# A change to a kernel

A Trainium2 kernel in raw Bass for eight cores. Each change is traced through the code before it is run; then its result is given, and at the end why.

## The inputs

From the reference program:

~~~python
D_MODEL = 1024
BATCH = 32
SEQ = 2048
DEPTH = 1
HEAD_DIM = 64
ROPE_THETA = 10000.0
BAND_BLOCK = 128
A_Q_HEADS = 8
A_KV_HEADS = 2
A_REP = A_Q_HEADS // A_KV_HEADS
A_WINDOW = 128
B_Q_HEADS = 8
B_KV_HEADS = 2
B_REP = B_Q_HEADS // B_KV_HEADS
CMP_BLOCK = 32
CMP_STRIDE = 16
CMP_HIDDEN = 256
SLC_BLOCK = 64
SLC_TOP_N = 16
B_WINDOW = 512
FFN_HIDDEN = ((-(-8 * D_MODEL // 3) + 255) // 256) * 256
ALPHA = (2 * DEPTH) ** 0.25
BETA = (8 * DEPTH) ** -0.25
LN_EPS = 1e-5
NEG = -1e30
BIG = 1e9
A_Q = A_Q_HEADS * HEAD_DIM
A_KV = A_KV_HEADS * HEAD_DIM
B_Q = B_Q_HEADS * HEAD_DIM
B_KV = B_KV_HEADS * HEAD_DIM
N_NSA_GATES = 3 * B_Q_HEADS
SPLIT_SIZES = (A_Q, A_KV, A_KV, B_Q, B_KV, B_KV, B_KV, B_KV, B_KV, B_KV, N_NSA_GATES, 2 * D_MODEL)
D_IN = A_Q + 2 * A_KV + B_Q + 6 * B_KV + N_NSA_GATES + 2 * D_MODEL
kernel_name = "hybrid_swa_sink_nsa_gated_deepnorm"
def setup_inputs(seed: int = 0) -> dict:
    key = jax.random.key(seed)
    ks = jax.random.split(key, 24)
    L = DEPTH
    def nrm(k, shape, scale):
        return jax.random.normal(k, shape, jnp.float32) * scale
    fan_c = CMP_BLOCK * HEAD_DIM
    return {
        "x": nrm(ks[0], (BATCH, SEQ, D_MODEL), 1.0),
        "w_in": nrm(ks[1], (L, D_MODEL, D_IN), D_MODEL ** -0.5),
        "sinks": nrm(ks[2], (L, A_Q_HEADS), 0.5),
        "cmp_pe_k": nrm(ks[3], (L, CMP_BLOCK, HEAD_DIM), 0.1),
        "cmp_w1_k": nrm(ks[4], (L, fan_c, CMP_HIDDEN), fan_c ** -0.5),
        "cmp_b1_k": nrm(ks[5], (L, CMP_HIDDEN), 0.01),
        "cmp_w2_k": nrm(ks[6], (L, CMP_HIDDEN, HEAD_DIM), CMP_HIDDEN ** -0.5),
        "cmp_pe_v": nrm(ks[7], (L, CMP_BLOCK, HEAD_DIM), 0.1),
        "cmp_w1_v": nrm(ks[8], (L, fan_c, CMP_HIDDEN), fan_c ** -0.5),
        "cmp_b1_v": nrm(ks[9], (L, CMP_HIDDEN), 0.01),
        "cmp_w2_v": nrm(ks[10], (L, CMP_HIDDEN, HEAD_DIM), CMP_HIDDEN ** -0.5),
        "w_proj_a": nrm(ks[11], (L, A_Q, D_MODEL), A_Q ** -0.5),
        "w_proj_b": nrm(ks[12], (L, B_Q, D_MODEL), B_Q ** -0.5),
        "w_out": nrm(ks[13], (L, D_MODEL, D_MODEL), BETA * D_MODEL ** -0.5),
        "ln1_g": 1.0 + nrm(ks[14], (L, D_MODEL), 0.01),
        "ln1_b": nrm(ks[15], (L, D_MODEL), 0.01),
        "w_gate": nrm(ks[16], (L, D_MODEL, FFN_HIDDEN), D_MODEL ** -0.5),
        "w_up": nrm(ks[17], (L, D_MODEL, FFN_HIDDEN), D_MODEL ** -0.5),
        "w_down": nrm(ks[18], (L, FFN_HIDDEN, D_MODEL), BETA * FFN_HIDDEN ** -0.5),
        "ln2_g": 1.0 + nrm(ks[19], (L, D_MODEL), 0.01),
        "ln2_b": nrm(ks[20], (L, D_MODEL), 0.01),
    }
~~~

## The kernel

This version passes the check below. Parts that the changes do not touch are left out, as marked.

~~~python
import numpy as np
from contextlib import ExitStack
import concourse.bass as bass
import concourse.mybir as mybir
from concourse.bass_utils import run_bass_kernel_spmd
F32 = mybir.dt.float32
BF16 = mybir.dt.bfloat16
AF = mybir.ActivationFunctionType
ALU = mybir.AluOpType
D = 1024
S = 2048
NT = 16
DH = 64
FFN = 2816
NHC = 22
ALPHA = 2.0 ** 0.25
# ... lines 17 to 31 left out
    own, old = k[None, :], k[None, :]
# ... lines 33 to 56 left out
    half = DH // 2
# ... lines 58 to 61 left out
    rope = np.stack([np.concatenate([cos] * 4, axis=0), np.concatenate([sin] * 4, axis=0)], axis=1)
    c["rope"] = np.ascontiguousarray(rope.reshape(128, 2, 4, 512).transpose(2, 0, 1, 3))
    tt = (np.arange(8, NT)[None, :, None] * 128 + np.arange(128)[:, None, None])
# ... lines 65 to 96 left out
    for nm in ("qa", "qn"):
# ... lines 98 to 117 left out
    for kv in ("k", "v"):
        w1 = np.asarray(inp["cmp_w1_" + kv][0], np.float32)
# ... lines 120 to 127 left out
    for nm in ("ln1_g", "ln1_b", "ln2_g", "ln2_b"):
        out[nm] = np.ascontiguousarray(np.broadcast_to(np.asarray(inp[nm][0], np.float32)[None, :], (128, D)))
    return out
W_KC, W_VC, W_K1, W_KW, W_QA, W_QB, W_GM, W_P, W_G, W_U = 0, 1, 2, 4, 5, 9, 13, 29, 37, 59
# ... lines 132 to 159 left out
M_ACT = 133120
# ... lines 161 to 164 left out
M_PT = 163520
# ... lines 166 to 169 left out
M_OT = 178176
M_YT = 194560
M_WOUT = 202752
M_ROPE1 = 219136
class Sem:
    def __init__(self, handle, known):
        self.handle = handle
        self.known = known
        self.n = 0
        self.marks = {}
    def mark(self, *key, by=1):
        self.n += by
        self.marks[key] = self.n
        return by
    def at(self, *key):
        if self.known is None:
            return 0
        return self.known[key]
class Engine:
    def __init__(self, queue):
        self.q = queue
        self.passed = {}
    def wait_ge(self, sem, value):
        if value > self.passed.get(id(sem), 0):
            self.q.wait_ge(sem.handle, value)
            self.passed[id(sem)] = value
def bf(ap):
    return ap.bitcast(BF16)
def block_units(c, g):
    q0 = 4 * c
# ... lines 200 to 205 stand in the diff
        lo = max(0, qt - 4)
# ... lines 207 to 210 left out
        units.append(("w", g, qt, qt))
# ... lines 212 to 223 stand in the diff
        self.fresh, self.last_head = [], False
class Plan:
    RINGS = {"z": 2, "t": 3, "o": 4, "row": 3}
    LAG = {"pe": 0.25, "act": 0.15, "dve": 0.12, "pool": 0.12}
    def __init__(self):
        self.pe = []
        self.table = {"act": [], "dve": [], "pool": [], "sp": []}
        self.bank = {}
        self.before = {}
        self.user = [None] * 8
        self.first = [None] * 8
        self.count = {r: 0 for r in self.RINGS}
        self.t_user = []
        self.row_user = []
        self.rset, self.set_of, self.o_of, self.z_of = [], {}, {}, {}
        self.w_block = []
        self.w_of = {}
        self.w_last = []
        self.w_seen = {}
        self.w_first = []
        self.units = []
# ... lines 245 to 250 left out
        self.pair_of = {u: i // 2 for i, u in enumerate(self.units)}
# ... lines 252 to 276 stand in the diff
        self.w_first.append(block not in self.w_seen)
        self.w_seen.setdefault(block, j)
        if j >= 6:
            self.task("sp", ("w", j), ("w", j), 0.1, [("pe", self.w_last[j - 6])], 1, 3.0)
        else:
            self.done["w", j] = 0.0
        self.w_last.append(items[-1])
        for it in items:
            self.w_of.setdefault(it, []).append(j)
    def t_slot(self, user):
        tj = self.take("t")
# ... lines 288 to 292 left out
    def kv(self, kv, tc):
        it = ("kv", kv, tc)
        self.dense(it, 1.75)
        self.task("act", ("kcl", kv, tc), ("kcl", kv, tc), 1.5, [("pe", it)] + ([("kcl", kv, tc - 1)] if tc else []), 1)
# ... lines 297 to 301 left out
        kind, k, tc = self.rset[n]
        kw = kind == "kw"
        tj, room = self.t_slot(("ro", n, h))
# ... lines 305 to 311 left out
    def rope_set(self, kind, k, tc):
        n = len(self.rset)
        self.rset.append((kind, k, tc))
        self.set_of[kind, k, tc] = n
        a, b = ("r", n, 0), ("r", n, 1)
        self.dense(a, 1.75, (), 2)
        u = self.rope_use(kind, tc)
        first = [("rope table", u)]
        if kind == "kw":
            self.half(n, 0, first + [("pe", a)])
            return
        self.dense(b, 1.75, (), 2)
        if kind == "q" and k >= 2:
            for h in range(2):
                zi = self.take("z")
                self.z_of[n, h] = zi
                self.task("act", ("zq", n, h, zi), ("zq", n, h), 0.59, [("pe", (a, b)[h])] +
                          ([("qd", zi - 2)] if zi >= 2 else []) + ([("zq", n, 0)] if h else []), 1)
                self.task("sp", ("qd", n, h, zi), ("qd", zi), 0.35, [("zq", n, h)] + self.query_score("c", k - 2, tc), 1, 2.0)
            first.append(("zq", n, 1))
        self.half(n, 0, first + [("pe", b)])
        self.half(n, 1, [("rope", n, 0)])
# ... lines 334 to 354 left out
    def merge(self, c, fc):
# ... lines 356 to 358 left out
        tj, room = self.t_slot(("y", c, fc))
# ... lines 360 to 368 left out
        self.task("pool", ("y", c, fc, tj), ("y", c, fc), 1.3, [("tm", c, fc, 1)] + ([("pe", ("c2", 4 * c - 1, 1))] if c else []), 1)
# ... lines 370 to 385 stand in the diff
        for hf in range(2):
# ... lines 387 to 400 left out
        tj, room = self.t_slot(("act", p, hc))
# ... lines 402 to 408 left out
    def down(self, tt):
        ri = self.row_user.index(("hrow", tt))
        for ch in range(2):
            it = ("dn", tt, ch)
            self.dense(it, 4.75)
            self.task("dve", ("pre2", tt, ch, ri), ("pre", 2, tt, ch), 0.72, [("pe", it), ("hrow", tt)], 1)
        self.norm(2, tt, ri)
        self.task("sp", ("out", tt, ri), ("out", tt), 0.1, [("addb", 2, tt)], 2, 3.0)
# ... lines 417 to 422 left out
    def attention(self):
        runs = 0
        for i, pair in enumerate(self.pairs):
# ... lines 426 to 430 left out
            for u in pair:
# ... lines 432 to 456 left out
                if kind == "c":
# ... lines 458 to 466 stand in the diff
            self.lane["P"].append(p)
    def stage(self, k, g, qt):
        kind = "a" if k == "stA" else "s"
        b = self.order_b(g, qt, 2)
        after = [("pe", ("S", self.pair_of[kind, b[0], b[1], b[1]]))] if b else []
# ... lines 472 to 480 left out
        after = [("pe", ("P", pair))] + ([("acc", "s") + b] if b else [])
        old = self.order_b(g, qt, 1)
# ... lines 483 to 507 left out
    def out_turn(self, a, g, qt, mark):
        it = ("otr", a, g, qt)
        c = qt // 4
        after = [mark]
        if c >= 2:
            after.append(("pe", ("p", c - 2, 7, 1)))
        if c == 1:
            after.append(("pe", ("v", NT - 1)))
# ... lines 516 to 551 stand in the diff
                    if c >= 1:
                        for f in range(6, 8):
                            self.merge(c - 1, f)
# ... lines 555 to 583 stand in the diff
            self.use(W_K1 + h, [("r", n, h)])
# ... lines 585 to 600 stand in the diff
    def release(self, item):
        k = item[0]
        if k == "kv":
            return ("kcl",) + item[1:]
        if k == "r":
            return ("rope", item[1], 0 if self.rset[item[1]][0] == "kw" else 1)
        if k in ("v", "kcmp", "cva"):
            return item
        if k == "c1":
            return ("gx",) + item[1:]
        if k == "g":
            return ("tg",) + item[1:]
        if k == "p":
            return ("tm",) + item[1:]
        if k in ("c2", "dn"):
            return ("pre", 1 if k == "c2" else 2) + item[1:]
        if k == "htr":
            return ("hT",) + item[1:]
        if k in ("otr", "aug"):
            return ("tr", item)
        if k == "S":
            return ("exp", item[1])
        if k == "gu":
            return ("act" if item[4] else "silu",) + item[1:4]
        if item[1] == "a":
            return ("da",) + item[2:]
        if item[1] == "c":
# ... lines 628 to 642 stand in the diff
        if p.place == "S":
            a = 2 * (p.item[1] % 2)
# ... lines 645 to 651 stand in the diff
        old = min(free, key=lambda b: self.claimed[b])
        return [(p.item, old)]
    def choose(self, t):
        ended = ("pe", ("P", len(self.pairs) - 1)) in self.done
        head = {k: (v[0] if v else None) for k, v in self.lane.items()}
        fits = {}
        for k, p in head.items():
            if p is None or p.open:
                continue
# ... lines 661 to 668 stand in the diff
            if p.open:
# ... lines 670 to 680 left out
        return next((k,) + fits[k] for k in order if k in fits)
# ... lines 682 to 688 stand in the diff
            return True
        n0, n1 = self.bounds[at], self.bounds[at + 1]
        return (self.size[at] - self.left[at]) * (n1 - n0) < self.size[at] * (self.spot - n0)
    def run(self):
# ... lines 693 to 719 left out
        while events:
# ... lines 721 to 731 left out
            for e in self.tasks:
                while free[e] <= t + 1e-9 and ready[e]:
# ... lines 734 to 740 stand in the diff
            if free["pe"] <= t + 1e-9:
                got = self.choose(t)
                if got is not None:
# ... lines 744 to 752 stand in the diff
                    if t - since > 1e-6:
# ... lines 754 to 765 left out
        assert not left, (left[:6], self.lane["D"][:1] and (self.lane["D"][0].item, self.lane["D"][0].open))
# ... lines 767 to 821 stand in the diff
        "p_dense", "p_score", "p_pv",
        "a_const", "a_z", "a_kc", "a_v", "a_gx", "a_gs", "a_kcmp", "a_exp", "a_tg", "a_hbf", "a_hT", "a_silu",
        "v_const", "v_step", "v_start", "v_cb", "v_gel", "v_h1", "v_t", "v_cva", "v_stage", "v_otok", "v_acc", "v_tmp",
# ... lines 825 to 830 stand in the diff
    def __init__(self, nseq, known):
        self.nseq = nseq
        self.known = known
        self.nc = bass.Bass("TRN2", target_bir_lowering=False, dynamic_dma_scratch_size=2048)
        nc = self.nc
        self.dr = {}
        for nm, shp in CONST_SPECS + WEIGHT_SPECS:
            self.dr[nm] = nc.dram_tensor(nm, list(shp), F32, kind="ExternalInput").ap()
        self.dr["x"] = nc.dram_tensor("x", [nseq, S, D], F32, kind="ExternalInput").ap()
        self.dr["xt"] = nc.dram_tensor("xt", [nseq, D, S], F32, kind="ExternalInput").ap()
        self.dr["out"] = nc.dram_tensor("out", [nseq, S, D], F32, kind="ExternalOutput").ap()
        for nm, shp in (("wblk", [N_BLK, 128, 8, 128]), ("wv", [128, 8, 408]), ("wout", [128, 8, D]), ("wd", [128, NHC, D]),
                        ("w1k", [128, 16, 256]), ("w1v", [128, 16, 256])):
            self.dr[nm + "_b"] = nc.dram_tensor(nm + "_b", shp, BF16, kind="Internal").ap()
        self.dr["h"] = nc.dram_tensor("h_rows", [nseq, S, D], F32, kind="Internal").ap()
        self.plan = Plan()
        self.begun = set()
        self.n_w = len(self.plan.w_block)
    def counts(self):
        return {name: sem.marks for name, sem in self.sems.items()}
    def at(self, name, off, shape, dt):
        return self.nc.alloc_sbuf_tensor_at(name, list(shape), dt, offset=self.base + off)
    def build(self):
        nc = self.nc
        with ExitStack() as es:
            E = es.enter_context
# ... lines 857 to 869 left out
            self.pair = [E(nc.psum_tensor("bpair%d" % i, [128, 1024], F32)) for i in range(4)]
# ... lines 871 to 875 left out
            for nm in names:
                self.sems[nm] = Sem(E(nc.semaphore(nm)), None if self.known is None else self.known[nm])
# ... lines 878 to 884 left out
    def place(self):
        at = self.at
        self.xT = at("xT", M_XT, [128, 8, S], BF16)
# ... lines 888 to 894 left out
        self.rows = [at("row%d" % i, M_ROWS + 4096 * i, [128, D], F32) for i in range(3)]
        self.hbf = [at("hbf%d" % i, M_HBF + 2048 * i, [128, D], BF16) for i in range(2)]
        self.ln = [at("lng", M_LN, [128, D], F32), at("lnb", M_LN + 4096, [128, D], F32)]
        self.tt = [at("t%d" % i, M_T + 4096 * i, [128, 2, 512], F32) for i in range(3)]
        self.zq = [at("zq%d" % i, M_ZQ + 1024 * i, [128, 512], BF16) for i in range(2)]
        self.ro = [at("ro%d" % i, M_O + 1024 * i, [128, 512], BF16) for i in range(4)]
        self.rope = [at("rope%d" % i, (M_ROPE0, M_ROPE1)[i], [128, 2, 512], F32) for i in range(2)]
# ... lines 902 to 908 left out
        self.wv = at("wv", M_OT + 8192, [128, 8, 408], BF16)
# ... lines 910 to 913 left out
# ... lines 914 to 925 stand in the diff
            for d, step in rows:
                if 0 <= sq + d < self.nseq:
                    step_fn(eng, sq + d, step)
# ... lines 929 to 933 left out
    def tslot(self, sq, tj):
        return self.tt[self.slot(sq, tj, len(self.plan.t_user), 3)]
    def wait_t_free(self, eng, sq, tj):
# ... lines 937 to 940 left out
        user = self.plan.t_user[b[1]]
        if user[0] == "ro":
            eng.wait_ge(s["g_ro"], s["g_ro"].at(b[0], user[1], user[2]))
        elif user[0] == "y":
            eng.wait_ge(s["g_y"], s["g_y"].at(b[0], user[1], user[2]))
        else:
            eng.wait_ge(s["v_act"], s["v_act"].at(b[0], user[1], user[2], 1))
    def pe_bank_free(self, pe, sq, item):
# ... lines 949 to 955 stand in the diff
                pe.wait_ge(s["a_kc"], s["a_kc"].at(q, it[1], it[2]))
            elif k == "r":
                pe.wait_ge(s["v_t"], s["v_t"].at(q, it[1], 0 if self.plan.rset[it[1]][0] == "kw" else 1))
# ... lines 959 to 990 left out
    def pool_program(self):
        pool = Engine(self.nc.gpsimd)
        self.pool_constants(pool)
# ... lines 994 to 1003 stand in the diff
# ... lines 1004 to 1010 left out
    def pool_block(self, pool, sq, j):
        s = self.sems
        if sq > 0 or not self.plan.w_first[j]:
            return
        if (sq, j, "pool") in self.begun:
            return
        self.begun.add((sq, j, "pool"))
        self.wait_block_free(pool, sq, j)
        d = s["d_wc%d" % (j % 6)]
        self.nc.gpsimd.dma_start(out=self.wr[j % 6][:], in_=self.dr["wblk"][self.plan.w_block[j]]).then_inc(
            d.handle, d.mark(sq, j, by=16))
# ... lines 1022 to 1030 left out
    def pool_input(self, pool, sq, c):
        s = self.sems
        if (sq, c, "x") in self.begun:
            return
        self.begun.add((sq, c, "x"))
        if sq > 0:
            pool.wait_ge(s["p_dense"], s["p_dense"].at(sq - 1, ("gu", c // 2, NHC - 1, 1, 1)))
        src = self.dr["xt"][sq].rearrange("(k p) t -> p k t", p=128)
        d = s["d_xT%d" % c]
# ... lines 1040 to 1046 stand in the diff
        if k == "w":
# ... lines 1048 to 1058 left out
        elif k == "eblk":
            if sq > 0:
                pool.wait_ge(s["p_dense"], s["p_dense"].at(sq - 1, self.last_down(sq - 1)))
            for i in range(2):
                g.dma_start(out=self.Ksl[64:96, i, :], in_=dr["eblk"]).then_inc(s["d_eblk"].handle, s["d_eblk"].mark(sq, by=16))
# ... lines 1064 to 1072 stand in the diff
                self.wait_down_region(pool, sq)
                g.dma_start(out=self.Wd[:, 2 * i:2 * i + 2, :], in_=dr["wd"][:, 2 * i:2 * i + 2, :]).then_inc(
# ... lines 1075 to 1079 left out
        elif k == "y":
            c, fc, tj = step[1:]
# ... lines 1082 to 1096 left out
    def wait_down_region(self, eng, sq):
        s = self.sems
# ... lines 1099 to 1105 stand in the diff
        s, g = self.sems, self.nc.gpsimd
        t = self.tslot(sq, tj)
        o = self.ro[oi % 4]
        pool.wait_ge(s["v_t"], s["v_t"].at(sq, n, h))
# ... lines 1110 to 1146 left out
    def sp_program(self):
        dr, s, q = self.dr, self.sems, self.nc.sync
        sp = Engine(q)
        for dst, src in ((self.sel_bias[:], "sel_bias"), (self.b1[:, 0:2], "b1k"), (self.b1[:, 2:4], "b1v"),
                         (self.esink[:], "sinks")):
            q.dma_start(out=dst, in_=dr[src]).then_inc(s["d_const_sp"].handle, s["d_const_sp"].mark("all", by=16))
        self.walk(sp, self.sp_step, self.plan.table["sp"])
# ... lines 1154 to 1159 stand in the diff
        dr, s, q = self.dr, self.sems, self.nc.sync
# ... lines 1161 to 1171 left out
        elif k == "ws":
            if sq == 0:
# ... lines 1174 to 1176 left out
                q.dma_start(out=dr["wblk_b"][self.plan.w_block[j]], in_=self.wr[j % 6][:]).then_inc(
# ... lines 1178 to 1180 left out
            self.sp_rope_table(sp, sq, step[1])
# ... lines 1182 to 1205 stand in the diff
                sp.wait_ge(s["d_store"], s["d_store"].at("wout"))
                q.dma_start(out=self.Wout[:], in_=dr["wout_b"]).then_inc(s["d_wout"].handle, s["d_wout"].mark(sq, by=16))
# ... lines 1208 to 1218 left out
        elif k == "wsd":
            if sq == 0:
                i = step[1]
                if i == 10:
                    sp.wait_ge(s["d_cast_wd"], s["d_cast_wd"].at(sq, i))
                    q.dma_start(out=dr["wd_b"], in_=self.Wd[:]).then_inc(s["d_store"].handle, s["d_store"].mark("wd", by=16))
        elif k == "lnw":
            ln = step[1]
# ... lines 1227 to 1233 stand in the diff
        elif k == "qd":
# ... lines 1235 to 1237 left out
        elif k in ("xrow", "hrow"):
            tt, ri = step[1:]
# ... lines 1240 to 1254 left out
        else:
            tt, ri = step[1:]
            ln, what, dst = (1, "xrow", dr["h"]) if k == "hst" else (2, "hrow", dr["out"])
            i = self.slot(sq, ri, 32, 3)
            d = s["d_st%d" % i]
            sp.wait_ge(s["v_row"], s["v_row"].at(sq, ln, tt))
            q.dma_start(out=dst[sq, tt * 128:(tt + 1) * 128, :], in_=self.rows[i][:]).then_inc(
                d.handle, d.mark(sq, what, tt, by=16))
            d.marks[("out", i)] = d.n
    def sp_rope_table(self, sp, sq, u):
        s = self.sems
# ... lines 1266 to 1277 stand in the diff
        if q >= 0:
# ... lines 1279 to 1282 left out
        kind, k, tc = self.plan.rset[n]
# ... lines 1284 to 1290 left out
    def sp_rotated(self, sp, sq, n, h, oi):
        s, q = self.sems, self.nc.sync
        kind, k, tc = self.plan.rset[n]
# ... lines 1294 to 1311 left out
        else:
            self.wait_queries_read(sp, sq, "sw", k - 2, tc)
            for j in range(4):
                q.dma_start(out=self.QB[k - 2][32 * h:32 * h + 32, j, :], in_=o[32 * j:32 * j + 32, :]).then_inc(
                    d.handle, d.mark(sq, oi, by=16))
# ... lines 1317 to 1330 stand in the diff
        if part == 0:
            self.pe_bank_free(pe, sq, it)
        n0, n1 = 8 * part // parts, 8 * (part + 1) // parts
        bank = self.bank[self.plan.bank[it]]
# ... lines 1335 to 1389 left out
        elif k == "dn":
            tt, ch = it[1:]
            d = s["d_cast_wd" if sq == 0 else "d_wd"]
# ... lines 1393 to 1399 stand in the diff
            i = t.transpose(bf(bank)[0:96, 0:128], self.selb[:, 0:96], self.ident[:])
# ... lines 1401 to 1438 left out
        for j, (kind, g, qt, kt) in enumerate(self.plan.pairs[i_]):
# ... lines 1440 to 1489 left out
        for j, (kind, g, qt, kt) in enumerate(self.plan.pairs[i_]):
# ... lines 1491 to 1616 left out
    def dve_run(self, dve, sq, step):
# ... lines 1618 to 1625 stand in the diff
        elif k == "rope":
# ... lines 1627 to 1632 left out
                v.tensor_tensor(out=self.cbias[:, j:j + 1], in0=self.bank[self.plan.bank["c1", kv, hc]][:, 256:257],
                                in1=self.b1[:, j:j + 1], op=ALU.add).then_inc(s["v_cb"].handle, s["v_cb"].mark(kv, hc))
# ... lines 1635 to 1654 left out
        elif k in ("stA", "stB"):
# ... lines 1656 to 1673 left out
        elif k in ("pre", "pre2"):
# ... lines 1675 to 1698 left out
        elif k == "addb":
            ln, tt, ri = step[1:]
# ... lines 1701 to 1703 left out
            v.scalar_tensor_tensor(out=x[:], in0=x[:], scalar=self.stats(ln, tt)[:, 15:16], in1=self.ln[1][:], op0=ALU.mult,
                                   op1=ALU.add).then_inc(s["v_row"].handle, s["v_row"].mark(sq, ln, tt))
        else:
            p, hc, tc, tj = step[1:]
            if (p, hc, tc) == (0, 0, 0):
# ... lines 1709 to 1716 stand in the diff
        kind, k, tc = self.plan.rset[n]
# ... lines 1718 to 1755 left out
        for kind, j, kt, src in (("s", 0, qt, self.Ksl), ("w", 4, qt, self.Kwa), ("w", 8, qt - 4, self.Kwa)):
# ... lines 1757 to 1862 left out
def build_program(nseq=SEQ_PER_CORE):
    first = Program(nseq, None)
# ... lines 1865 to 1886 left out
~~~

## The check

Each version is built for the chip and then run in the instruction-level simulator with its race detector on. The run must end, and the outputs must be finite and agree with the reference within bounds. A version can fail by a data race, a semaphore race, a deadlock, NaN or inf, wrong values, a read of memory that it has not written, or a refusal by the build. The simulator fills memory that was never written with NaN and refuses most reads of bytes that still belong to an earlier tile. The race detector takes semaphore waits and drains, with what follows from them, as order. Queue order serves between TensorE's matmuls and transposes, except in the row-tile case below; on another engine it does not order a compute instruction's write after an earlier compute instruction's read, whatever the distance. It also counts as data races, when nothing orders them, two engines on one PSUM bank and 32-partition quadrant, reads included; two matmuls from different row tiles of one tiling mode into one bank and quadrant; and two Pool instructions in which different Q7 cores both read or both write the same 16 partitions, the cores being counted from each operand's start partition. A wait on an engine's compute instruction covers its earlier compute instructions. Most reads of SBUF or PSUM bytes last written under another tensor's name are refused, padding included.

## Change 1, to the kernel above

~~~diff
--- before.py
+++ after.py
@@ -200,6 +200,8 @@
     units = [("c", g, q0, 0)]
     for qt in range(q0, q0 + 4):
         units += [("a", g, qt, kt) for kt in (qt - 1, qt) if kt >= 0]
+    if c == 0 and g == 0:
+        units = units[1:] + units[:1]
     for qt in range(q0, q0 + 4):
         if qt + 1 < q0 + 4:
             units.append(("c", g, qt + 1, 0))
@@ -212,12 +214,13 @@
         units += [("s", g, qt, kt) for kt in range(qt + 1)]
     return units
 class Task:
-    def __init__(self, step, key, dur, rank, lag, after):
-        self.step, self.key, self.dur, self.rank, self.lag = step, key, dur, rank, lag
+    def __init__(self, d, step, key, dur, rank, lag, after):
+        self.d, self.step, self.key, self.dur, self.rank, self.lag = d, step, key, dur, rank, lag
         self.open = set(after)
         self.ready = 0.0
 class Piece:
-    def __init__(self, item, part, parts, dur, after, place=None, block=None):
+    def __init__(self, d, item, part, parts, dur, after, place=None, block=None, ring=(6, 7)):
+        self.d, self.ring = d, ring
         self.item, self.part, self.parts, self.dur = item, part, parts, dur
         self.open = set(after)
         self.place, self.block = place, block
@@ -252,25 +255,25 @@
         self.tasks = {"act": [], "dve": [], "pool": [], "sp": []}
         self.lane = {"P": [], "S": [], "D": []}
         self.turns = []
-        self.block = None
+        self.block, self.d, self.ring = None, 0, (6, 7)
         self.done, self.ended = {}, {}
         self.make()
         self.run()
         self.finish_tables()
     def task(self, eng, step, key, dur, after, rank=3, lag=None):
-        self.tasks[eng].append(Task(step, key, dur, rank, self.LAG.get(eng, 0.0) if lag is None else lag, after))
+        self.tasks[eng].append(Task(self.d, step, key, dur, rank, self.LAG.get(eng, 0.0) if lag is None else lag, after))
     def take(self, ring):
         i = self.count[ring]
         self.count[ring] += 1
         return i
     def dense(self, item, dur, after=(), parts=1):
         for i in range(parts):
-            self.lane["D"].append(Piece(item, i, parts, dur / parts, list(after) + [("w",) + w for w in self.blocks_of(item)]
-                                        if i == 0 else (), "any", self.block))
+            self.lane["D"].append(Piece(self.d, item, i, parts, dur / parts, list(after) + [("w",) + w for w in self.blocks_of(item)]
+                                        if i == 0 else (), "any", self.block, self.ring))
     def blocks_of(self, item):
         return [(j,) for j in self.w_of.get(item, [])]
     def turn(self, item, dur, after):
-        self.turns.append(Piece(item, 0, 1, dur, after, "any"))
+        self.turns.append(Piece(0, item, 0, 1, dur, after, "any"))
     def use(self, block, items):
         j = len(self.w_block)
         self.w_block.append(block)
@@ -370,16 +373,28 @@
     def row(self, what, tt):
         ri = self.take("row")
         self.row_user.append((what, tt))
-        b = self.row_user[ri - 3] if ri >= 3 else None
-        self.task("sp", (what, tt, ri), (what, tt), 0.1, [("rows",)] + ([("hst" if b[0] == "xrow" else "out", b[1])] if b else []) +
-                  ([("hbf", b[1])] if b and b[0] == "xrow" else []) + ([("hst", tt)] if what == "hrow" else []), 2, 4.0)
-        return ri
+    def row_load(self, ri):
+        what, tt = self.row_user[ri]
+        b = self.row_user[ri - 3]
+        self.d = -1 if ri >= 27 else 0
+        after = [("hst" if b[0] == "xrow" else "out", b[1])]
+        if b[0] == "xrow":
+            after.append(("hbf", b[1]))
+        if what == "hrow" and self.d == 0:
+            after.append(("hst", tt))
+        self.task("sp", (what, tt, ri), (what, tt) if not 24 <= ri < 27 else ("later", tt), 0.1, after, 2, 4.0)
+        if 24 <= ri < 27:
+            self.done[what, tt] = 0.0
+        self.d = 0
     def norm(self, ln, tt, ri):
         x = (ln, tt)
-        old = (ln, tt - 3) if tt >= 3 else (1, tt + 13) if ln == 2 else None
+        if ln == 2 and tt >= 8:
+            old = (2, tt + 3) if tt < NT - 3 else None
+        else:
+            old = (ln, tt - 3) if tt >= 3 else (1, tt + 13) if ln == 2 else None
         self.task("dve", ("ln", ln, tt, ri), ("ln",) + x, 1.65, [("pre", ln, tt, 1)] + ([("addb",) + old] if old else []), 4)
         self.task("pool", ("rstd", ln, tt), ("rstd",) + x, 1.2, [("ln",) + x], 0)
-        self.task("dve", ("norm", ln, tt, ri), ("norm",) + x, 1.32, [("ln",) + x, ("lnw", ln)], 4)
+        self.task("dve", ("norm", ln, tt, ri), ("norm",) + x, 1.32, [("ln",) + x] + ([("lnw", ln)] if self.d == 0 else []), 4)
         self.task("dve", ("addb", ln, tt, ri), ("addb",) + x, 1.32, [("norm",) + x, ("rstd",) + x], 4)
     def c2(self, tt):
         ri = self.row_user.index(("xrow", tt))
@@ -458,9 +473,9 @@
                     self.stage("stB", g, qt)
                 if kind in "asw" and kt == qt:
                     self.branch(kind, g, qt, i)
-            self.lane["S"].append(Piece(("S", i), 0, 1, dur, after, "S"))
+            self.lane["S"].append(Piece(0, ("S", i), 0, 1, dur, after, "S"))
             self.task("act", ("exp", i), ("exp", i), 1.03, [("pe", ("S", i))] + ([("pe", ("P", i - 3))] if i >= 3 else []), 1)
-            p = Piece(("P", i), 0, 1, pdur, pafter, "P")
+            p = Piece(0, ("P", i), 0, 1, pdur, pafter, "P")
             for r in fresh:
                 p.fresh.append((r, 4 + runs % 2))
                 runs += 1
@@ -516,36 +531,45 @@
         self.turn(it, 0.2, after)
         self.task("dve", ("tr", it), ("tr", it), 0.3, [("pe", it)], 2)
     def make(self):
-        for u in range(7):
-            if u < 2:
-                self.done["rope table", u] = 0.0
+        self.done["rope table", 0] = 0.0
         for tt in range(NT):
             self.row("xrow", tt)
-        for tt in range(NT):
+        for tt in list(range(8)) + list(range(NT - 1, 7, -1)):
             self.row("hrow", tt)
-        self.task("dve", ("start",), ("start",), 1.0, [], 0)
-        for m, t in ((("w1", 0), 8.0), (("w1", 1), 12.0), (("wv",), 16.0), (("lnw", 1), 40.0), (("rows",), 30.0)):
-            self.task("sp", None, m, 0.0, [], 0, t)
-        self.block = -1
+        for ri in range(32):
+            self.row_load(ri)
+        self.overlap()
+        down = ("pe", ("dn", 8, 1))
+        self.task("dve", ("start",), ("start",), 1.0, [("pe", ("c1", 1, 1))], 0)
+        for kv in range(2):
+            self.task("sp", ("w1", kv), ("w1", kv), 0.1, [("pe", ("dn", 10, 1))], 1, 6.0 + 5.0 * kv)
+        self.task("sp", ("wv",), ("wv",), 0.1, [down], 1, 6.0)
+        self.task("sp", ("rope", 1), ("rope table", 1), 0.1, [down], 1, 4.0)
+        self.task("sp", ("lnw", 1), ("lnw", 1), 0.1, [("addb", 2, 8)], 2, 4.0)
+        self.task("sp", ("lnw", 2), ("lnw", 2), 0.1, [("addb", 1, NT - 1)], 2, 4.0)
+        self.task("pool", ("eblk",), ("eblk",), 0.6, [down], 3)
+        self.block, self.ring = -1, range(8)
         self.prologue()
+        self.ring = (6, 7)
         self.lane["D"][-1].last_head = True
         for c in range(4):
             for g in range(2):
                 self.block = 2 * c + g
                 if g == 0:
-                    self.queries(c, 1)
+                    if c > 0:
+                        self.queries(c, 1)
                     if c == 0:
                         self.keys(1)
-                        for tt in range(4, 8):
+                        for tt in range(4, 10):
                             self.value(tt)
-                        self.keys(2)
                     else:
+                        if c < 3:
+                            self.keys(c + 1)
                         for f in range(6):
                             self.merge(c - 1, f)
                 else:
                     if c == 0:
-                        self.keys(3)
-                        for tt in range(8, 16):
+                        for tt in range(10, 16):
                             self.value(tt)
                     if c < 3:
                         self.queries(c + 1, 0)
@@ -555,29 +579,31 @@
                         for tt in range(4 * c - 4, 4 * c):
                             self.c2(tt)
         self.attention()
-        self.block = 8
+        self.block, self.ring = 8, range(8)
         for f in range(8):
             self.merge(3, f)
         for tt in range(12, 16):
             self.c2(tt)
-        self.task("sp", None, ("lnw", 2), 0.0, [("addb", 1, NT - 1)], 2, 4.0)
         for p in range(2):
             for hc in range(NHC):
                 self.channel(p, hc)
-            for tt in range(8 * p, 8 * p + 8):
-                self.down(tt)
+            if p == 0:
+                for tt in range(8):
+                    self.down(tt)
         ends = {}
         for n, (kind, k, tc) in enumerate(self.rset):
             ends[self.rope_use(kind, tc)] = (n, 0 if kind == "kw" else 1)
         self.rope_last = ends
-        for u in range(2, 7):
+        for u in range(2, 4):
             self.task("sp", ("rope", u), ("rope table", u), 0.1, [("rope",) + ends[u - 2]], 1, 4.0)
+    def query_set(self, c, k):
+        n = len(self.rset)
+        for h in range(2):
+            self.use((W_QA, W_QB)[k // 2] + 2 * (k % 2) + h, [("r", n, h)])
+        self.rope_set("q", k, c)
     def queries(self, c, g):
-        for k in (2 + g, g):
-            n = len(self.rset)
-            for h in range(2):
-                self.use((W_QA, W_QB)[k // 2] + 2 * (k % 2) + h, [("r", n, h)])
-            self.rope_set("q", k, c)
+        self.query_set(c, 2 + g)
+        self.query_set(c, g)
     def keys(self, tc):
         n = len(self.rset)
         for h in range(2):
@@ -585,16 +611,33 @@
         self.rope_set("k1", 0, tc)
         self.use(W_KW, [("r", n + 1, 0)])
         self.rope_set("kw", 0, tc)
-    def prologue(self):
+    def overlap(self):
+        self.block, self.d, self.ring = -2, -1, (0, 1, 2, 3)
+        for tt in range(NT - 1, 7, -1):
+            self.down(tt)
+        downs, self.lane["D"] = self.lane["D"], []
+        self.d, self.ring = 0, (4, 5, 6, 7)
+        self.query_set(0, 2)
+        self.query_set(0, 0)
+        self.query_set(0, 3)
         for kv in range(2):
             self.use((W_KC, W_VC)[kv], [("kv", kv, tc) for tc in range(4)])
-            for tc in range(4):
-                self.kv(kv, tc)
-        self.keys(0)
+        for half in range(2):
+            for kv in range(2):
+                for tc in (2 * half, 2 * half + 1):
+                    self.kv(kv, tc)
+        self.query_set(0, 1)
+        early, self.lane["D"] = self.lane["D"], []
+        for x in downs:
+            self.lane["D"].append(x)
+            item = early[0].item if early else None
+            while early and early[0].item == item:
+                self.lane["D"].append(early.pop(0))
+    def prologue(self):
         for kv in range(2):
             for hc in range(2):
                 self.comp(kv, hc)
-        self.queries(0, 0)
+        self.keys(0)
         for tt in range(4):
             self.value(tt)
         self.comp_out()
@@ -628,15 +671,15 @@
             return ("dc",) + item[2:]
         return ("db", item[1]) + item[2:]
     def empty(self, b):
-        return self.user[b] is None or self.release(self.user[b]) in self.done
-    def claim(self, item, b):
+        return self.user[b] is None or self.release(self.user[b][1]) in self.done
+    def claim(self, d, item, b):
         self.bank[item] = b
         if self.user[b] is None:
-            self.first[b] = item
+            self.first[b] = (d, item)
             self.before.setdefault(item, [])
         else:
-            self.before.setdefault(item, []).append((0, self.user[b]))
-        self.user[b] = item
+            self.before.setdefault(item, []).append((self.user[b][0] - d, self.user[b][1]))
+        self.user[b] = (d, item)
     def banks_for(self, p, solo):
         if p.part > 0 or p.place is None:
             return []
@@ -645,7 +688,7 @@
             return [(p.item, b) for b in (a, a + 1)] if self.empty(a) and self.empty(a + 1) else None
         if p.place == "P":
             return p.fresh if all(self.empty(b) for r, b in p.fresh) else None
-        ring = range(8) if solo else (6, 7)
+        ring = range(8) if solo else p.ring
         free = [b for b in ring if self.empty(b)]
         if not free:
             return None
@@ -661,8 +704,7 @@
             if k == "D":
                 if p.block > self.now() or p.block == 8 and not ended:
                     continue
-            solo = k == "D" and p.block in (-1, 8)
-            b = self.banks_for(p, solo)
+            b = self.banks_for(p, False)
             if b is not None:
                 fits[k] = (p, b)
         for p in self.turns:
@@ -682,7 +724,7 @@
     def now(self):
         return next((b for b in range(8) if self.spot < self.bounds[b + 1]), 8) if self.switched else -1
     def behind(self, p):
-        if p.block in (-1, 8):
+        if p.block in (-2, -1, 8):
             return False
         at = self.now()
         if p.block < at:
@@ -734,7 +776,7 @@
                     x = min(ready[e], key=lambda x: (x.rank, x.ready))
                     ready[e].remove(x)
                     if x.step is not None:
-                        self.table[e].append((t, 0, x.step))
+                        self.table[e].append((t, x.d, x.step))
                     free[e] = t + x.dur
                     events.append((t + x.dur, None))
                     events.append((t + x.dur + x.lag, x.key))
@@ -744,9 +786,9 @@
                     k, p, banks = got
                     (self.turns if k in ("aug", "turn") else self.lane[k]).remove(p)
                     for r, b in banks:
-                        self.claim(r, b)
+                        self.claim(p.d, r, b)
                         self.claimed[b] = t
-                    self.pe.append((p.item, p.part, p.parts))
+                    self.pe.append((p.d, (p.item, p.part, p.parts)))
                     if k == "D":
                         self.middle = p.parts - 1 - p.part
                         self.left[p.block] -= 1
@@ -767,55 +809,49 @@
         for e, ts in self.tasks.items():
             assert all(x.key in self.done for x in ts), e
         self.t = since
-    def push(self, eng, t, *step):
-        self.table[eng].append((t, 0, step))
+    def push(self, eng, t, *step, d=0):
+        self.table[eng].append((t, d, step))
     def finish_tables(self):
         T = self.T = self.t
         for b in range(8):
-            self.before[self.first[b]].append((-1, self.user[b]))
+            d, item = self.first[b]
+            self.before[item].append((self.user[b][0] - 1 - d, self.user[b][1]))
         n = len(self.w_block)
         ended = self.ended
         for j in range(n):
-            t = ended[self.w_last[j - 6]] - (T if j < 6 else 0.0)
             if j < 6:
-                self.push("sp", t + 0.1, "w", j)
-            self.push("pool", t + 0.3, "w", j)
+                t, d = ended[self.w_last[j - 6]], 1
+                self.push("sp", t + 0.1, "w", j, d=1)
+            else:
+                t, d = ended[self.w_last[j - 6]], 0
+            self.push("pool", t + 0.3, "w", j, d=d)
             if self.w_first[j]:
-                self.push("sp", t + 6.0, "ws", j)
+                self.push("sp", t + 6.0, "ws", j, d=d)
         for c in range(4):
-            self.push("pool", ended["gu", c // 2, NHC - 1, 1, 1] - T + 0.2 + 0.1 * c, "xT", c)
-        self.push("sp", self.done[("rope",) + self.rope_last[6]] - T, "rope", 0)
-        self.push("sp", 0.3, "rope", 1)
-        self.push("sp", 0.1, "w1", 0)
-        self.push("sp", 0.2, "w1", 1)
-        self.push("sp", 0.4, "wv")
-        for nm in ("w1", "wv", "eblk"):
+            self.push("pool", ended["gu", c // 2, NHC - 1, 1, 1] + 0.2 + 0.1 * c, "xT", c, d=1)
+        self.push("sp", self.done[("rope",) + self.rope_last[2]], "rope", 0, d=1)
+        for nm in ("w1", "wv"):
             self.push("pool", 0.1, nm)
-        self.push("sp", 6.0, "wsv")
         t = ended["c1", 1, 1]
         self.push("sp", t, "wout")
         self.push("pool", t, "wout")
         self.push("sp", t + 20.0, "wsout")
-        self.push("sp", 30.0, "lnw", 1)
         t = ended["c2", 15, 1]
-        self.push("sp", self.done["addb", 1, NT - 1] + 0.1, "lnw", 2)
         self.push("sp", t, "wd")
         for i in range(11):
             self.push("pool", t + 12.0 * i / 2, "wd", i)
             self.push("sp", t + 12.0 * i / 2 + 9.0, "wsd", i)
+        for i, nm in enumerate(("w1k", "w1v", "wv")):
+            self.push("pool", ended["dn", 2 + 2 * i, 0], "keep", nm)
         for eng, rows in self.table.items():
             out = []
             for i, (t, d, step) in enumerate(rows):
-                if t < 0:
-                    t, d = t + T, 1
-                elif t >= T:
-                    t, d = t - T, -1
+                if t >= T:
+                    t, d = t - T, d - 1
                 out.append((t, i, d, step))
             self.table[eng] = [(d, step) for t, i, d, step in sorted(out, key=lambda r: r[:2])]
     @staticmethod
     def rope_use(kind, tc):
-        if kind == "q" and tc >= 1:
-            return 3 + tc
         return tc
 class Program:
     SEMS = [
@@ -825,6 +861,7 @@
         "v_tr", "v_selb", "v_tm", "v_pre", "v_ln", "v_nrm", "v_row", "v_act",
         "g_step", "g_ro", "g_acc", "g_ot", "g_y", "g_std",
         "d_const_sp", "d_const_pool", "d_w1k", "d_w1v", "d_wv", "d_wout", "d_wd", "d_eblk", "d_ln", "d_store",
+        "d_keep_w1k", "d_keep_w1v", "d_keep_wv",
         "d_cast_w1k", "d_cast_w1v", "d_cast_wv", "d_cast_wout", "d_cast_wd",
     ]
     SLOTS = {"d_xT": 4, "d_wr": 6, "d_wc": 6, "d_ws": 6, "d_rope": 2, "d_z": 2, "d_o": 4, "d_ld": 3, "d_st": 3}
@@ -914,12 +951,12 @@
         self.tmpo = [at("tmpo%d" % i, M_ACC + 2048 + 1024 * i, [128, 256], F32) for i in range(2)]
         self.h1T = at("h1T", M_ACC, [128, 2, 2, 254], BF16)
         self.OT = [at("OT%d" % i, M_OT + 8192 * i, [128, 8, 512], BF16) for i in range(2)]
-        self.kc2 = [at("kc2", M_OT, [128, 2, 8, 128], BF16), at("vc2", M_OT + 4096, [128, 2, 8, 128], BF16)]
+        self.kc2 = [at("kc2", M_PT, [128, 2, 8, 128], BF16), at("vc2", M_PT + 4096, [128, 2, 8, 128], BF16)]
         self.yT = at("yT", M_YT, [128, 8, 512], BF16)
         self.gel = [at("gel%d" % i, M_YT + 4064 * i, [128, 4, 254], F32) for i in range(2)]
         self.Wout = at("Wout", M_WOUT, [128, 8, D], BF16)
-        self.w1 = [at("w1k", M_WOUT, [128, 16, 256], BF16), at("w1v", M_WOUT + 8192, [128, 16, 256], BF16)]
-        self.actv = at("actv", M_ACT, [128, NHC, 1024], BF16)
+        self.w1 = [at("w1k", M_PT - 16384, [128, 16, 256], BF16), at("w1v", M_PT - 8192, [128, 16, 256], BF16)]
+        self.actv = at("actv", M_ACT, [128, 8, NHC, 128], BF16)
         self.Wd = at("Wd", M_WD, [128, NHC, D], BF16)
     def walk(self, eng, step_fn, rows):
         for sq in range(-1, self.nseq + 1):
@@ -949,7 +986,7 @@
         s = self.sems
         for d, it in self.plan.before[item]:
             q = sq + d
-            if q < 0:
+            if not 0 <= q < self.nseq:
                 continue
             k = it[0]
             if k == "kv":
@@ -994,10 +1031,10 @@
         self.walk(pool, self.pool_step, self.plan.table["pool"])
     def pool_constants(self, pool):
         s, g, dr = self.sems, self.nc.gpsimd, self.dr
-        self.pool_block(pool, 0, 0)
-        self.pool_input(pool, 0, 0)
-        for c in range(1, 4):
-            self.pool_block(pool, 0, c)
+        for c in range(4):
+            if c < 3:
+                self.pool_block(pool, 0, 2 * c)
+                self.pool_block(pool, 0, 2 * c + 1)
             self.pool_input(pool, 0, c)
         g.memset(self.mhalf[:], -0.5).then_inc(s["g_step"].handle, s["g_step"].mark())
         pool.wait_ge(s["v_const"], s["v_const"].at("all"))
@@ -1040,7 +1077,7 @@
         self.nc.gpsimd.dma_start(out=self.xT[:, :, c * 512:(c + 1) * 512], in_=src[:, :, c * 512:(c + 1) * 512]).then_inc(
             d.handle, d.mark(sq, by=16))
     def last_down(self, sq):
-        return ("dn", NT - 1, 1)
+        return ("dn", 8, 1)
     def pool_step(self, pool, sq, step):
         dr, s, g = self.dr, self.sems, self.nc.gpsimd
         k = step[0]
@@ -1064,9 +1101,13 @@
         elif k == "wout":
             if sq == 0:
                 pool.wait_ge(s["p_dense"], s["p_dense"].at(sq, ("c1", 1, 1)))
-                pool.wait_ge(s["d_store"], s["d_store"].at("w1"))
                 g.dma_start(out=self.Wout[:], in_=dr["wout"]).then_inc(
                     s["d_cast_wout"].handle, s["d_cast_wout"].mark(sq, by=16))
+        elif k == "keep":
+            if sq == 0:
+                nm = step[1]
+                d = s["d_keep_" + nm]
+                g.dma_start(out=dr[nm + "_b"], in_=dr[nm]).then_inc(d.handle, d.mark(by=16))
         elif k == "wd":
             if sq == 0:
                 i = step[1]
@@ -1099,7 +1140,7 @@
         eng.wait_ge(s["p_dense"], s["p_dense"].at(sq, ("c2", NT - 1, 1)))
         if sq == 0:
             eng.wait_ge(s["d_store"], s["d_store"].at("wout"))
-        eng.wait_ge(s["v_t"], s["v_t"].at(sq, *self.plan.rope_last[5]))
+        eng.wait_ge(s["v_t"], s["v_t"].at(sq, *self.plan.rope_last[3]))
     def stats(self, ln, tt):
         return self.lnst[:, 32 * (tt % 3):32 * (tt % 3) + 32]
     def pool_rotate(self, pool, sq, n, h, tj, oi):
@@ -1154,6 +1195,8 @@
         for i in range(3):
             sp.wait_ge(s["d_st%d" % i], s["d_st%d" % i].at("out", i))
         sp.wait_ge(s["d_store"], s["d_store"].at("wd"))
+        for nm in ("w1k", "w1v", "wv"):
+            sp.wait_ge(s["d_keep_" + nm], s["d_keep_" + nm].at())
         for i in range(6):
             sp.wait_ge(s["d_ws%d" % i], s["d_ws%d" % i].at("last"))
     def sp_step(self, sp, sq, step):
@@ -1182,24 +1225,15 @@
         elif k == "w1":
             kv = step[1]
             if sq > 0:
-                sp.wait_ge(s["p_dense"], s["p_dense"].at(sq - 1, self.last_down(sq - 1)))
-                sp.wait_ge(s["d_store"], s["d_store"].at("w1"))
+                sp.wait_ge(s["p_dense"], s["p_dense"].at(sq - 1, ("dn", 10, 1)))
+                sp.wait_ge(s["d_keep_w1" + "kv"[kv]], s["d_keep_w1" + "kv"[kv]].at())
                 d = s["d_w1" + "kv"[kv]]
                 q.dma_start(out=self.w1[kv][:], in_=dr["w1%s_b" % "kv"[kv]]).then_inc(d.handle, d.mark(sq, by=16))
         elif k == "wv":
             if sq > 0:
                 sp.wait_ge(s["p_dense"], s["p_dense"].at(sq - 1, self.last_down(sq - 1)))
-                sp.wait_ge(s["d_store"], s["d_store"].at("wv"))
+                sp.wait_ge(s["d_keep_wv"], s["d_keep_wv"].at())
                 q.dma_start(out=self.wv[:], in_=dr["wv_b"]).then_inc(s["d_wv"].handle, s["d_wv"].mark(sq, by=16))
-        elif k == "wsv":
-            if sq == 0:
-                for kv in range(2):
-                    sp.wait_ge(s["d_cast_w1" + "kv"[kv]], s["d_cast_w1" + "kv"[kv]].at(sq))
-                    q.dma_start(out=dr["w1%s_b" % "kv"[kv]], in_=self.w1[kv][:]).then_inc(
-                        s["d_store"].handle, s["d_store"].mark("w1", by=16))
-                sp.wait_ge(s["d_cast_wv"], s["d_cast_wv"].at(sq))
-                q.dma_start(out=dr["wv_b"], in_=self.wv[:]).then_inc(s["d_store"].handle, s["d_store"].mark("wv", by=16))
-                s["d_store"].marks[("w1",)] = s["d_store"].n
         elif k == "wout":
             if sq > 0:
                 sp.wait_ge(s["p_dense"], s["p_dense"].at(sq, ("c1", 1, 1)))
@@ -1227,7 +1261,7 @@
             if ln == 2:
                 sp.wait_ge(s["v_row"], s["v_row"].at(sq, 1, NT - 1))
             elif sq > 0:
-                sp.wait_ge(s["v_row"], s["v_row"].at(sq - 1, 2, NT - 1))
+                sp.wait_ge(s["v_row"], s["v_row"].at(sq - 1, 2, 8))
             for i in range(2):
                 q.dma_start(out=self.ln[i][:], in_=dr["ln%d_%s" % (ln, "gb"[i])]).then_inc(
                     s["d_ln"].handle, s["d_ln"].mark(sq, ln, by=16))
@@ -1266,12 +1300,11 @@
         if u >= 2:
             sp.wait_ge(s["v_t"], s["v_t"].at(sq, *self.plan.rope_last[u - 2]))
         elif sq > 0:
-            sp.wait_ge(s["v_t"], s["v_t"].at(sq - 1, *self.plan.rope_last[6 - u]))
+            sp.wait_ge(s["v_t"], s["v_t"].at(sq - 1, *self.plan.rope_last[2 + u]))
             if u == 1:
                 sp.wait_ge(s["p_dense"], s["p_dense"].at(sq - 1, self.last_down(sq - 1)))
         d = s["d_rope%d" % (u % 2)]
-        tc = (0, 1, 2, 3, 1, 2, 3)[u]
-        self.nc.sync.dma_start(out=self.rope[u % 2][:], in_=self.dr["rope"][tc]).then_inc(d.handle, d.mark(sq, u, by=16))
+        self.nc.sync.dma_start(out=self.rope[u % 2][:], in_=self.dr["rope"][u]).then_inc(d.handle, d.mark(sq, u, by=16))
     def wait_queries_read(self, sp, sq, kind, gr, tc):
         s = self.sems
         q, c = (sq, tc - 1) if tc > 0 else (sq - 1, 3)
@@ -1317,14 +1350,15 @@
         s["d_o%d" % (oi % 4)].marks[(sq, "set", n, h)] = d.n
     def pe_program(self):
         pe = Engine(self.nc.tensor)
-        for sq in range(self.nseq):
-            for item, part, parts in self.plan.pe:
-                if item[0] == "S":
-                    self.pe_scores(pe, sq, item[1])
-                elif item[0] == "P":
-                    self.pe_values(pe, sq, item[1])
-                else:
-                    self.pe_item(pe, sq, item, part, parts)
+        self.walk(pe, self.pe_step, self.plan.pe)
+    def pe_step(self, pe, sq, step):
+        item, part, parts = step
+        if item[0] == "S":
+            self.pe_scores(pe, sq, item[1])
+        elif item[0] == "P":
+            self.pe_values(pe, sq, item[1])
+        else:
+            self.pe_item(pe, sq, item, part, parts)
     def pe_item(self, pe, sq, it, part, parts):
         s, t = self.sems, self.nc.tensor
         k = it[0]
@@ -1393,7 +1427,7 @@
             pe.wait_ge(d, d.at(sq, 10))
             for hc in range(NHC):
                 pe.wait_ge(s["v_act"], s["v_act"].at(sq, tt // 8, hc, tt % 8 // 4))
-                i = t.matmul(bank, self.actv[:, hc, tt % 8 * 128:(tt % 8 + 1) * 128], self.Wd[:, hc, ch * 512:(ch + 1) * 512],
+                i = t.matmul(bank, self.actv[:, tt % 8, hc, :], self.Wd[:, hc, ch * 512:(ch + 1) * 512],
                              start=hc == 0, stop=hc == NHC - 1)
         elif k == "aug":
             pe.wait_ge(s["v_selb"], s["v_selb"].at(sq, it[1], it[2]))
@@ -1618,8 +1652,8 @@
         s, v = self.sems, self.nc.vector
         k = step[0]
         if k == "start":
+            dve.wait_ge(s["p_dense"], s["p_dense"].at(sq, ("c1", 1, 1)))
             if sq > 0:
-                dve.wait_ge(s["p_dense"], s["p_dense"].at(sq - 1, self.last_down(sq - 1)))
                 v.memset(self.selb[:, 0:64], 0.0)
             v.memset(self.V[:, 0:2, :, 64:65], 1.0)
             v.memset(self.V[:, 2:6, :, 64:65], 2.0).then_inc(s["v_start"].handle, s["v_start"].mark(sq))
@@ -1709,8 +1743,8 @@
                 dve.wait_ge(s["g_ot"], s["g_ot"].at(sq, 1, NT - 1))
             dve.wait_ge(s["a_silu"], s["a_silu"].at(sq, p, hc, tc))
             dve.wait_ge(s["p_dense"], s["p_dense"].at(sq, ("gu", p, hc, tc, 1)))
-            v.tensor_tensor(out=self.actv[:, hc, tc * 512:(tc + 1) * 512], in0=self.tslot(sq, tj)[:, tc, :],
-                            in1=self.bank[self.plan.bank["gu", p, hc, tc, 1]], op=ALU.mult).then_inc(
+            v.tensor_tensor(out=self.actv[:, 4 * tc:4 * tc + 4, hc, :], in0=self.tslot(sq, tj)[:, tc, :].rearrange("p (a b) -> p a b", b=128),
+                            in1=self.bank[self.plan.bank["gu", p, hc, tc, 1]].rearrange("p (a b) -> p a b", b=128), op=ALU.mult).then_inc(
                 s["v_act"].handle, s["v_act"].mark(sq, p, hc, tc))
     def dve_rope(self, dve, sq, n, h, tj):
         s, v = self.sems, self.nc.vector
~~~

### Trace

1. The hunks, in order.
   - `block_units`: the first "c" unit of (c=0, g=0) moves behind the seven "a" units.
   - `Task`, `Piece`, `dense`, `claim`, `before`: each carries a sequence offset `d`, and a piece carries a bank ring.
   - `row`/`row_load`/`norm`: hrow order 0..7, 15..8; rows 27..31 get d=-1.
   - `make`, `overlap`, `prologue`: the eight last downs run at the head of the next sequence, interleaved with query and kv work. Rope tables go from 7 to 4.
   - `finish_tables`: pushes with d=1, "keep" steps, no "wsv".
   - Memory: kc2/vc2 to `M_PT`, w1 to `M_PT - 16384`, actv as [128, 8, NHC, 128].
   - Runtime: `pe_bank_free` bounds, `last_down` = ("dn", 8, 1), the w1/wv/start/lnw/rope waits, three `d_keep` semaphores, the walk for PE.

2. Unit order. c=0, g=0 has 1+2+2+2 = 7 "a" units, then c. The eight units still fill four pairs, so later pairs keep their alignment. The compressed score now comes later, which suits `comp_out` ending the prologue. Nothing is lost here.

3. Offsets of `d`. An item with offset d runs at trip s for sequence s+d. `claim` stores `self.user[b][0] - d`, so q = sq + d_user − d_item, which is s + d_user. `first` stores `user − 1 − d`, which is s − 1 + d_user. Both are right.
   - Trip s=0: dn has sq=-1 and `walk` skips it. A later d=0 item with a dn predecessor gets q=-1 and skips the wait; no such matmul ran.
   - Trip s=nseq: only d=-1 items run. Could a dn's listed predecessor be a skipped d=0 item, hiding a real older user? Downs use ring (0,1,2,3) and early items (4,5,6,7), so each dn follows a dn or is `first`. `first` names the prior trip's last user with q = sq + 0 − 1 + 1 = sq, in range. The split rings close it.

4. actv in bytes. One tt slice is 22·128·2 = 5632. From 133120 the slices start at 133120, 138752, 144384, 150016, 155648, 161280, 166912, 172544, and the end is 178176 = `M_OT`.
   - w1k takes 147136..155328: slices 2 and 3 and none of slice 4 (tt 10, 11). w1v takes 155328..163520: slices 3, 4, 5 (tt 11, 12, 13).
   - Downs run 15, 14, ..., 8, and the load waits on ("dn", 10, 1), so tt 15..10 have been read. That covers both buffers.
   - kc2/vc2 take 163520..171712: slices 5 and 6 (tt 13, 14).

5. Is kc2 written by ScalarE before tt 13 is read? `overlap` alternates one down with one early item. The first six early items are the halves of three query sets, so lane D reads dn15,0 q, dn15,1 q, dn14,0 q, dn14,1 q, dn13,0 q, dn13,1 q, dn12,0 kv. The `kcl` task follows kv on PE, and lane D is taken from its head. TensorE matmuls complete in program order per the Trainium skill's TensorE page, so kv's count covers dn 13. The runtime wait of `kcl` is not printed; evacuating kv's bank needs it.

6. Later users of those bytes. V's memset in "start" now waits `p_dense` at ("c1", 1, 1), after w1's last reader and after every dn. Keys(0) moved behind `comp`, so rotated-key writes descend from PE work after c1. Values follow too. PT overwrites kc2 only through exps of scores issued after the prologue.

7. actv writes. `out=self.actv[:, 4*tc:4*tc+4, hc, :]` is [128,4,128], as are both rearranged inputs: one SBUF and one PSUM, legal for VectorE. The reader uses `[:, tt % 8, hc, :]` and waits `tt % 8 // 4`, the same tc. Do p=1 writes overtake tt 0..7 readers? DVE waits on ("gu",1,...), queued on PE behind dn 7. Closed.

8. Rows. ri 0..2 index `row_user[-3..-1]`, hrow 10, 9, 8, whose "out" runs in the same trip for sq−1. ri 24..26 load with d=0 and their done mark is preset, so dn 15..13 find them. ri 27 waits out 15. 32 rows and three slots are unchanged.

9. Statistics slots are tt%3: after 5, 6, 7 (slots 2, 0, 1) come 15, 14, 13 (0, 2, 1). Does ln(2,15) write slot 0 with no order after addb(2,6)? The row chain covers only out 5. But pre2 waits on dn 15, which waits on `v_act` up to (1, 21), DVE instructions planned after addb 6; the wait covers them. The ln step's own waits are not printed. A wait there on tile tt−3 would hang, and no printed line shows one.

10. LN tables. lnw 1 waits `v_row` (sq−1, 2, 8), the last addb in the new order; lnw 2 waits (sq, 1, 15). The d=-1 norms precede lnw 1.

11. Rope. Use u = tc: table 0 feeds the early queries and keys(0), table 1 keys(1) and queries(1). Tables 2 and 3 wait `rope_last[0]` and `[1]`. Across sequences slot u waits `rope_last[2+u]`, and u=1 adds the last down, since rope1 ends at 223232. `wait_down_region` uses `rope_last[3]`, slot 1's last user.

12. Removed stores. The w1/wv SBUF stores are gone, and with them the waits that kept Wout and OT off those reads. The "keep" DMAs go DRAM to DRAM with a cast on GpSimd, which the DMA page assigns to that queue. Each has its own semaphore, marked once with key () and read by `.at()`. Consumers at sq>0 wait on it and the end of `sp_program` does too. Their DRAM targets are written once.

13. Wd store at sq=0 against the wv load at sq=1: no printed wait of the wv load names "wd". The old w1 load printed none either; ordering lines may be among those left out (ACT, "wd" steps), so this stays unresolved and is not a finding.

14. Weight slots. The number of `use` calls is unchanged (16 query sets, 4 key sets, 2 kv). Blocks 0..5 are now the three early query sets and `pool_constants` loads exactly those six. `self.left[p.block]` with block −2 depends on an unprinted table.

15. Forecast: no printed line yields a fault. The riskiest access is the early kc2 write over actv slices 5 and 6, closed by the interleave that puts kv behind ("dn", 13, 1). The remaining risk is the unprinted ln waits and the Wd store order.

Verdict before the run: it passes the check (chance of passing: 71 in 100).

### Result

The version failed with a data race.

~~~text
RaceCondition: Single-core race (core 0)
WRITE(rope0_77) without proper synchronization with prior op READ(rope0_77) which is DVE instruction #52, but this WRITE is only synchronized with DVE instructions through #50. The current op is SDMA packets on HWDGE queue of SP (qSPDynamicHW) engines 0,1,2,3,4,5,6,7,8,9,10,11,12,13,14,15 (#80 on engine 0).
Prior Instruction I-44796 : DVE TensorTensor out=[dt.float32@t0_68_set:[[1024, 128], [1, 512]]] in=[dt.float32@bpair1_set:[[1024, 128], [1, 512]], dt.float32@rope0_77_set:[[1024, 128], [1, 512]]] op=AluOpType.mult 
Current Instruction I-2768 :  SP DMACopy out=[dt.float32@rope0_77_set:[[1024, 128], [1, 1024]]] in=[dt.float32@rope_set+262144:[[1024, 128], [1, 1024]]] queue=qSPDynamicHW mode=Copy oob_is_err=True cce_op=AluOpType.bypass single_packet=False ant_dge_precooked=True  update:S[d_rope0]+=16
~~~

## Trying a fix

The SP write of `rope0` reads the table at element 262144, which is 2 · 131072: table 2, ordered only through DVE #50. DVE #52 still reads `rope0`, writes `t0` and reads `bpair1`. Early query sets use banks 4 to 7, so the reader is a prologue key set. Its halves take t 8, 9 and 10, and only t 9, half (4, 1), lands in `t0`. `ends` names (5, 0), the last set created. The "kw" half does not follow the "k1" half, so DVE can run (5, 0) first. Moving `keys(0)` behind all four query sets set this off; formerly a query set ended table 0. A repair must wait for the half DVE executes last, for every table. Choosing it from the finished plan cures every reader of `rope_last`.

~~~diff
--- before.py
+++ after.py
@@ -591,10 +591,9 @@
                 for tt in range(8):
                     self.down(tt)
-        ends = {}
+        self.rope_ends = {}
         for n, (kind, k, tc) in enumerate(self.rset):
-            ends[self.rope_use(kind, tc)] = (n, 0 if kind == "kw" else 1)
-        self.rope_last = ends
+            self.rope_ends.setdefault(self.rope_use(kind, tc), []).append((n, 0 if kind == "kw" else 1))
         for u in range(2, 4):
-            self.task("sp", ("rope", u), ("rope table", u), 0.1, [("rope",) + ends[u - 2]], 1, 4.0)
+            self.task("sp", ("rope", u), ("rope table", u), 0.1, [("rope",) + e for e in self.rope_ends[u - 2]], 1, 4.0)
     def query_set(self, c, k):
         n = len(self.rset)
@@ -814,4 +813,5 @@
     def finish_tables(self):
         T = self.T = self.t
+        self.rope_last = {u: max(ends, key=lambda e: self.done[("rope",) + e]) for u, ends in self.rope_ends.items()}
         for b in range(8):
             d, item = self.first[b]
~~~

The planned load now follows every set of its table, and the runtime wait names the half with the latest planned completion. DVE executes its table in that order, so the wait covers (4, 1) and all other readers. No buffer or semaphore is added. The risk is a left-out line that reads `rope_last` before `finish_tables`, and a fault hidden behind this early race, such as a left-out statistics wait that assumes ascending tiles. Chance of passing: 70 in 100.

The patched version passed the check.

The run confirms the cure: both halves of `("k1", 0, 0)` are now planned before load 2, and `rope_last` names the half planned last (not run on a chip). The early downs and the moved `keys(0)` stay; load 2 waits only for reads of the table it replaces. The same choice serves tables 1 to 3, which no run tested alone. That t 9 lands in `t0` rests on the left-out body of `slot`, a guess.

## Why change 1 failed

A load into a reused table slot must be ordered after every DVE half that reads the old table. A single wait on one of those halves does that only when it names the half that runs last. `min(ready[e], key=lambda x: (x.rank, x.ready))` builds the DVE table, so creation order does not decide which half that is.

In the passing kernel, table 0 ended with `queries(0, 1)`, limited to banks 6 and 7. Two banks for two-bank sets force each set to wait for both halves of the one before; `range(8)` does not. The prologue had eight banks before the change as well, through `solo`, so what exposed the fault was the new place of `keys(0)` at the end of table 0. The Trainium skill's page "Trainium Architecture — The Big Picture" calls unsynchronised concurrent access to the same memory a real hazard, so a chip could read the wrong table (not run).

The trace in hindsight. Step 11 went wrong. It accepted "Tables 2 and 3 wait `rope_last[0]` and `[1]`", which quotes the code rightly, without asking which set each entry names or whether its DVE half runs last. Entry 0 named the "kw" half; entries 1 to 3 name query sets on banks 6 and 7. Step 15's "no printed line yields a fault" fell with it: the printed wait in `sp_rope_table` and the printed order of the sets hold the fault.

The check to make there was on release: `release` holds both k1 banks until half 1, and the ring decides whether kw can be placed before that.

The recounts in steps 4, 5, 8 and 14 agree with the code. The open questions in steps 9 and 13 concern lines the patch leaves alone, and the patched version passed with them.

To carry over. When a change reorders the users of a buffer or widens their bank ring, check that a wait on the "last" user still names the instruction the schedule runs last; creation order in a list is not issue order on the engine.
